# A change to a kernel

A Trainium2 kernel in Tile. Each change is traced through the code before it is run; then its result is given, and at the end why.

## The inputs

From the reference program:

~~~python
D_MODEL = 1024
BATCH = 1
SEQ = 256
DEPTH = 2
D_MIX = D_MODEL
SSD_INNER = D_MODEL // 2
SSD_HEAD_DIM = 64
SSD_HEADS = SSD_INNER // SSD_HEAD_DIM
SSD_GROUPS = 2
SSD_HEADS_PER_GROUP = SSD_HEADS // SSD_GROUPS
SSD_STATE = 64
SSD_CONV = 4
SSD_CHUNK = 128
SSD_CONV_DIM = SSD_INNER + 2 * SSD_GROUPS * SSD_STATE
DT_MIN = 0.001
DT_MAX = 0.1
MLA_HEADS = 4
MLA_Q_RANK = D_MODEL // 4
MLA_KV_RANK = D_MODEL // 8
MLA_NOPE = 64
MLA_ROPE = 32
MLA_V = 64
MLA_OUT = MLA_HEADS * MLA_V
MLA_SCALE = (MLA_NOPE + MLA_ROPE) ** -0.5
MLA_Q_BLOCK = 128
ROPE_THETA = 10000.0
GM_GROUPS = 4
GM_GROUP_DIM = 64
GM_WIDTH = GM_GROUPS * GM_GROUP_DIM
GM_CHUNK = 128
IN_SIZES = (SSD_INNER, SSD_INNER, SSD_GROUPS * SSD_STATE, SSD_GROUPS * SSD_STATE, SSD_HEADS,
            MLA_Q_RANK, MLA_KV_RANK, MLA_ROPE, GM_WIDTH, GM_WIDTH)
D_IN = sum(IN_SIZES)
D_FF = 2816
N_EXPERTS = 8
TOP_K = 2
DN_ALPHA = (2 * DEPTH) ** 0.25
DN_BETA = (8 * DEPTH) ** -0.25
LN_EPS = 1e-5
RMS_EPS = 1e-6
~~~

The reference program's inputs, by name, type and shape:

~~~text
x: float32 [1, 256, 1024]
c: float32 [1, 1024]
ln0_g: float32 [1024]
ln0_b: float32 [1024]
ada_w: float32 [2, 2, 1024, 3072]
ada_b: float32 [2, 2, 3072]
post_ln_g: float32 [2, 2, 1024]
post_ln_b: float32 [2, 2, 1024]
w_in: float32 [2, 1024, 2216]
ssd_conv_w: float32 [2, 4, 768]
ssd_conv_b: float32 [2, 768]
ssd_dt_bias: float32 [2, 8]
ssd_a_log: float32 [2, 8]
ssd_d: float32 [2, 8]
ssd_norm_w: float32 [2, 512]
mla_q_norm: float32 [2, 256]
mla_w_qb: float32 [2, 256, 384]
mla_kv_norm: float32 [2, 128]
mla_w_kvb: float32 [2, 128, 512]
gm_ln_g: float32 [2, 256]
gm_ln_b: float32 [2, 256]
gm_w_s: float32 [2, 4, 128, 128]
gm_b_s: float32 [2, 4, 128]
w_out: float32 [2, 1024, 1024]
ffn_w1: float32 [1, 1024, 2816]
ffn_w3: float32 [1, 1024, 2816]
ffn_w2: float32 [1, 2816, 1024]
moe_router: float32 [1, 1024, 8]
moe_w1: float32 [1, 8, 1024, 2816]
moe_w3: float32 [1, 8, 1024, 2816]
moe_w2: float32 [1, 8, 2816, 1024]
~~~

## The kernel

This version passes the check below. Parts that the changes do not touch are left out, as marked.

~~~python
import math
from contextlib import ExitStack
import numpy as np
import concourse.bass as bass
import concourse.tile as tile
from concourse import mybir
from concourse._compat import with_exitstack
F = mybir.dt.float32
FR = mybir.dt.float32r
BF = mybir.dt.bfloat16
I32 = mybir.dt.int32
AF = mybir.ActivationFunctionType
# ... lines 13 to 18 stand in the diff
NH = 8
FF = 2816
NE = 8
NCH = 33
ALPHA = 4.0 ** 0.25
LN_EPS = 1e-5
# ... lines 25 to 30 stand in the diff
R_CW, R_CB, R_D, R_NW, R_QN, R_KN, R_ADA, R_LN, R_END = 0, 24, 30, 34, 38, 40, 41, 73, 121
OUT_E = [6, 7, 4, 5, 0, 1, 2, 3]
@with_exitstack
def tile_decoder(ctx: ExitStack, tc: tile.TileContext, x_in, c_t, cst, prm, rows, lnrows, gateb, ada, w_in, w_out,
                 w_qb, w_kvb, w_s, b_s, router, ffn, moe, out, stop=99):
    nc = tc.nc
    pe, act, dve, pool, sp = nc.tensor, nc.scalar, nc.vector, nc.gpsimd, nc.sync
    cp = ctx.enter_context(tc.tile_pool(name="cp", bufs=1))
    ring = ctx.enter_context(tc.tile_pool(name="ring", bufs=6))
    spl = ctx.enter_context(tc.tile_pool(name="spl", bufs=4))
    xp = ctx.enter_context(tc.tile_pool(name="xp", bufs=1))
    gp = ctx.enter_context(tc.tile_pool(name="gp", bufs=2))
    acp = ctx.enter_context(tc.tile_pool(name="acp", bufs=4, space=bass.MemoryType.PSUM))
    phase = ctx.enter_context(ExitStack())
# ... lines 45 to 52 stand in the diff
        uid[0] += 1
        return f"{s}_{uid[0]}"
    def mmt(shape, dt=F):
        return mmp.tile(shape, dt, tag="mm", name=nm("mm"))
    def act_t(shape, dt=F):
        return acp.tile(shape, dt, tag="acc", name=nm("acc"))
    def f32(ap):
        return ap.bitcast(F)
    sc_t = cp.tile([P, KD], F, name="sc_t")
    sp.dma_start(sc_t, c_t)
    ident = cp.tile([P, P], F, name="ident")
    sp.dma_start(ident, cst[:, C_ID:C_ID + 128])
    prm_sb = cp.tile([P, 2, R_END], F, name="prm_sb")
    sp.dma_start(prm_sb, prm)
    x = xp.tile([P, 2, D], F, tag="x", name="x0")
    k_sb = cp.tile([P, C_END], F, name="k_sb")
    tri = k_sb[:, C_TRI:C_TRI + 256]
    triu = k_sb[:, C_TRI:C_TRI + 128]
    ones = k_sb[:, C_TRI + 128:C_TRI + 256]
    strict = k_sb[:, C_STRI:C_STRI + 128]
    rope = k_sb[:, C_ROPE:C_ROPE + 256]
    lk = k_sb[:, C_LK:C_LK + 128]
    sel = k_sb[:, C_SEL:C_SEL + 1]
    iota = k_sb[:, C_IOTA:C_IOTA + 128]
    gateb_sb = pa.tile([97, D], F, name="gateb_sb")
    sel_r = cp.tile([P, 1], FR, name="sel_r")
    mhalf = cp.tile([P, 1], F, name="mhalf")
    pool.memset(mhalf, -0.5)
    cs_rep = pa.tile([P, KD, 32], F, name="cs_rep")
    sil = cp.tile([P, KD], F, name="sil")
    act.activation(sil, sc_t, AF.Silu)
    dve.tensor_copy(cs_rep, sil[:, :, None].to_broadcast([P, KD, 32]))
    ident_bf = cp.tile([P, P], BF, name="ident_bf")
    neg_bf = pa.tile([P, 256], BF, name="neg_bf")
    ident_r = cp.tile([P, P], FR, name="ident_r")
    def late_consts():
        sp.dma_start(k_sb, cst[:, 128:])
        for i in range(4):
            sp.dma_start(gateb_sb[32 * i:32 * i + 1, :], gateb[i:i + 1, :])
        dve.tensor_copy(sel_r, sel)
        dve.tensor_copy(ident_bf, ident)
        dve.tensor_copy(neg_bf, k_sb[:, C_NEG:C_NEG + 256])
        dve.tensor_copy(ident_r, ident)
    def chunk(src):
        t = ring.tile([P, 2048], F, tag="w", name=nm("w"))
        sp.dma_start(t, src)
        return t
    nsplit = [0]
    def split(src, shape, pool_share=0):
        hi = spl.tile(shape, FR, tag="whi", name=nm("whi"))
        lo = spl.tile(shape, FR, tag="wlo", name=nm("wlo"))
        act.activation(hi, src, AF.Copy)
        nsplit[0] += 1
        eng = pool if pool_share and nsplit[0] % pool_share == 0 else dve
        eng.tensor_tensor(lo, src, f32(hi), op=OP.subtract)
        return hi, lo
    def mm3(out_ap, a, b, start, stop):
        (ah, al), (bh, bl) = a, b
        pe.matmul(out_ap, ah, bh, start=start, stop=False)
        pe.matmul(out_ap, ah, bl, start=False, stop=False)
        pe.matmul(out_ap, al, bh, start=False, stop=stop)
# ... lines 114 to 129 stand in the diff
            col = sm.tile([P, 4], F, tag="col", name=nm("col"))
            dve.tensor_reduce(col, pc[:, :, :, 0], axis=AX.X, op=OP.add)
            b0 = R_ADA + 16 * (i % 2) + 4 * j
            dve.scalar_tensor_tensor(ad.ss[:, 4 * j:4 * j + 4], col, 0.0 if j < 2 else 1.0,
                                     prm_sb[:, i // 2, b0:b0 + 4], op0=OP.add, op1=OP.add)
# ... lines 135 to 153 stand in the diff
    def fold(i, ad):
        g0 = R_LN + 16 * (i // 2)
        g, b = prm_sb[:, i % 2, g0:g0 + 8], prm_sb[:, i % 2, g0 + 8:g0 + 16]
        ad.sc = cp.tile([P, KD], F, name=f"sc{i}")
        ad.sh = cp.tile([P, KD], F, name=f"sh{i}")
        dve.tensor_tensor(ad.sc, ad.ss[:, 8:16], g, op=OP.mult)
        dve.tensor_tensor(ad.sh, ad.ss[:, 8:16], b, op=OP.mult)
        dve.tensor_tensor(ad.sh, ad.sh, ad.ss[:, 0:8], op=OP.add)
    def rstd(dst, var, eps, shape, scale=1.0):
        dve.tensor_scalar(dst, var, scale, eps, op0=OP.mult, op1=OP.add)
        pool.tensor_tensor(dst, dst, mhalf.to_broadcast(shape) if len(shape) == 2 else mhalf[:, :, None].to_broadcast(shape),
                           op=OP.pow)
    def ln_stats(r, width):
        n = (width + 511) // 512
        st = sm.tile([P, n, 6], F, tag="bnst", name=nm("bnst"))
        return st, [lambda u=u: dve.bn_stats(st[:, u, :], r[:, 512 * u:min(width, 512 * u + 512)]) for u in range(n)]
    def ln_finish(st):
        mv = sm.tile([P, 2], F, tag="mv", name=nm("mv"))
        dve.bn_aggr(mv, st)
        rs = sm.tile([P, 1], F, tag="rs", name=nm("rs"))
        rstd(rs, mv[:, 1:2], LN_EPS, [P, 1])
        return mv[:, 0:1], rs
    def normalise(r):
        st, steps = ln_stats(r, D)
        for f in steps:
            f()
        mu, rs = ln_finish(st)
        dve.tensor_scalar(r, r, mu, rs, op0=OP.subtract, op1=OP.mult)
# ... lines 182 to 185 left out
    def affine(x, i):
        t = ln_chunk(i)
        for u in range(2):
            pool.tensor_tensor(x[:, u, :], x[:, u, :], t[:, 0, :], op=OP.mult)
            pool.tensor_tensor(x[:, u, :], x[:, u, :], t[:, 1, :], op=OP.add)
# ... lines 191 to 196 left out
                t = tp.tile([P, 512], F, tag="t2", name=nm("res"))
# ... lines 198 to 204 left out
        tiles = [act_t([P, 2, T]) for _ in range(4)]
# ... lines 206 to 209 left out
    def modulated_t(tiles, ad):
        hhi = hp.tile([P, KD, T], FR, tag="hhi", name=nm("hhi"))
        hlo = hp.tile([P, KD, T], FR, tag="hlo", name=nm("hlo"))
        for q in range(4):
            tmp = wk.tile([P, 2, T], F, tag="t2", name=nm("htmp"))
            for u in range(2):
                k = 2 * q + u
                if u == 0:
                    act.activation(tmp[:, u, :], tiles[q][:, u, :], AF.Identity, bias=ad.sh[:, k:k + 1],
                                   scale=ad.sc[:, k:k + 1])
# ... lines 220 to 224 left out
        return hhi, hlo
    def mixer(l, x, tiles, ad, fill):
        fill = list(fill)
        def filler(n):
            for _ in range(min(n, len(fill))):
                fill.pop(0)()
        wq_sb = pa.tile([P, 2, 512], F, tag="wq", name=nm("wq"))
        wkv_sb = pa.tile([P, 512], F, tag="wkv", name=nm("wkv"))
        ws_sb = pa.tile([P, 4, P], F, tag="ws", name=nm("ws"))
        bs_sb = pa.tile([4, T], F, tag="bs", name=nm("bs"))
        rw = pa.tile([P, 528], F, tag="rw", name=nm("rw"))
        pr = prm_sb[:, l, :]
        def small():
            sp.dma_start(rw, rows[l:l + 1].to_broadcast([P, 528]))
            sp.dma_start(wkv_sb, w_kvb[l])
            sp.dma_start(wq_sb, w_qb[l])
            sp.dma_start(ws_sb, w_s[l])
            sp.dma_start(bs_sb, b_s[l])
            for g in range(4):
                pool.tensor_tensor(ws_sb[:, g, :], ws_sb[:, g, :], triu, op=OP.mult)
        hhi, hlo = modulated_t(tiles, ad)
        def proj(j):
            w = chunk(w_in[l, j]).rearrange("p (k c) -> p k c", k=KD)
            ps = mmt([P, 2, T])
            for u in range(2):
                wh, wl = split(w[:, :, u * P:u * P + P], [P, KD, P])
                for k in range(KD):
                    mm3(ps[:, u, :], (wh[:, k, :], wl[:, k, :]), (hhi[:, k, :], hlo[:, k, :]),
                        k == 0, k == KD - 1)
# ... lines 254 to 259 stand in the diff
                acc = wk.tile([P, T], F, tag="conv", name=nm("conv"))
                act.activation(acc, ps[:, u, :], AF.Identity, bias=pr[:, R_CB + cc:R_CB + cc + 1],
                               scale=pr[:, R_CW + 4 * cc + 3:R_CW + 4 * cc + 4])
                for s in range(1, 4):
                    wc = R_CW + 4 * cc + 3 - s
                    dve.scalar_tensor_tensor(acc[:, s:], ps[:, u, :T - s], pr[:, wc:wc + 1], acc[:, s:],
                                             op0=OP.mult, op1=OP.add)
                o = wk.tile([P, T], F, tag="xbc", name=nm("xbc"), bufs=6)
                act.activation(o, acc, AF.Silu)
                xbc.append(o)
        def rms_cols(src, groups, n, width):
            sq = wk.tile([P, groups * n, T], F, tag="q_all", name=nm("sq"), bufs=1)
            act.activation(sq, src, AF.Square)
            pss = mmt([P, groups, 2])
            for g in range(groups):
                for i in range(2):
                    for u in range(n):
                        pe.matmul(pss[:, g, i:i + 1], sq[:, g * n + u, i * P:i * P + P], ones[:, 0:1],
                                  start=(u == 0), stop=(u == n - 1))
            rs = sm.tile([P, groups, 2], F, tag="rsc", name=nm("rsc"))
            rstd(rs, pss, RMS_EPS, [P, groups, 2], scale=1.0 / width)
            return rs
        def row_bcast(cols):
            pb = mmt([P, T])
            for i in range(2):
                dg = wk.tile([P, P], F, tag="diag", name=nm("diag"))
# ... lines 286 to 350 stand in the diff
            py = act_t([P, T])
# ... lines 352 to 370 stand in the diff
                dve.tensor_scalar(pr_t[:, P:], pr_t[:, P:], sums[:, 1:2], None, op0=OP.mult)
                pt = mmt([P, 384])
                for u3 in range(3):
                    pe.transpose(pt[:, u3 * P:u3 * P + P], pr_t[:, u3 * P:u3 * P + P], ident)
                pt_sb = wk.tile([P, 384], F, tag="t15", name=nm("pt_sb"), bufs=4)
# ... lines 376 to 383 stand in the diff
        def zgate(j):
            psz = proj(4 + j)
            o = wk.tile([P, 2, T], F, tag="zs", name=nm("zs"))
            act.activation(o, psz, AF.Silu)
            zs.append(o)
# ... lines 389 to 512 stand in the diff
        po = [act_t([P, 512]) for _ in range(4)]
        last = []
        def out_mm(n, e, whl, i):
            wh, wl = whl
            ts = slice(i * P, i * P + P)
            for hf in range(2):
                hs = slice(512 * hf, 512 * hf + 512)
                mm3(po[2 * i + hf], (yhi[:, e, ts], ylo[:, e, ts]), (wh[:, hs], wl[:, hs]), n == 0, n == 7)
        for j in range(4):
            w = chunk(w_out[l, j]).rearrange("p (e c) -> p e c", e=2)
            e0 = OUT_E[2 * j]
            act.activation(yhi[:, e0:e0 + 2, :], yt[:, e0:e0 + 2, :], AF.Copy)
            dve.tensor_tensor(ylo[:, e0:e0 + 2, :], yt[:, e0:e0 + 2, :], f32(yhi)[:, e0:e0 + 2, :], op=OP.subtract)
            whl = [split(w[:, u, :], [P, D]) for u in range(2)]
            order = [(u, i) for u in range(2) for i in range(2)] if j < 3 else [(u, i) for i in range(2) for u in range(2)]
            for u, i in order:
                out_mm(2 * j + u, e0 + u, whl[u], i)
        return residual(x, ad, lambda i, hf: po[2 * i + hf], wk)
    def dense(x, tiles, ad, fill):
        fill = list(fill)
        hhi, hlo = modulated_t(tiles, ad)
        po = [act_t([P, 512]) for _ in range(4)]
        pend = None
        def second(pj, gh, gl, w2):
            whl = [split(w2[:, u, :], [P, D]) for u in range(2)]
            order = [(u, i) for u in range(2) for i in range(2)] if pj < 10 else [(u, i) for i in range(2) for u in range(2)]
            for u, i in order:
                wh, wl = whl[u]
                for hf in range(2):
                    ts, hs = slice(i * P, i * P + P), slice(512 * hf, 512 * hf + 512)
# ... lines 543 to 559 left out
            gh = wk.tile([P, 2, T], FR, tag="xdt", name=nm("gh"))
            gl = wk.tile([P, 2, T], FR, tag="g2", name=nm("gl"))
# ... lines 562 to 572 left out
    def moe_mixer(x, tiles, ad, mp, xtp):
# ... lines 574 to 598 left out
        mx = mp.tile([P, 2], F, name="lmx")
        dve.tensor_reduce(mx, lg, axis=AX.X, op=OP.max)
# ... lines 601 to 758 left out
        with tc.If(over > CAP):
            with tc.For_i(0, NE) as ei:
# ... lines 761 to 765 left out
                    pk = sm.tile(s3, F, tag="pk", name=nm("pk"))
# ... lines 767 to 788 left out
                for b in range(6):
# ... lines 790 to 810 left out
                    for q in range(nf // 2):
                        w = chunk_of(n).rearrange("p (k c) -> p k c", k=2)
                        n += 1
                        for u in range(2):
                            j = 2 * q + u
                            for hf in range(2):
                                pe.matmul(po[hf], th[:, j, :], w[:, u, 512 * hf:512 * hf + 512],
                                          start=(b == 0 and j == 0), stop=(b == 5 and j == 1))
                o2 = mp.tile([P, D], F, tag="ol", name="o2")
                for hf in range(2):
                    dve.tensor_copy(o2[:, 512 * hf:512 * hf + 512], po[hf])
                for i in range(2):
                    pt = act_t([P, P])
                    pe.transpose(pt, h2[:, i, :], ident)
                    ht2 = mp.tile([P, P], F, tag="tl", name=nm("ht2"), bufs=2)
                    dve.tensor_copy(ht2, pt)
                    for hf in range(2):
                        hs = slice(512 * hf, 512 * hf + 512)
                        ps = mmt([P, 512])
                        pe.matmul(ps, ht2, o2[:, hs], start=True, stop=True)
                        dve.scalar_tensor_tensor(yacc[:, i, hs], ps, own[2][:, i:i + 1], yacc[:, i, hs],
                                                 op0=OP.mult, op1=OP.add)
        x = residual(x, ad, lambda i, hf: yacc[:, i, 512 * hf:512 * hf + 512], sm)
        t = ln_chunk(4)
        for u in range(2):
            dve.tensor_tensor(x[:, u, :], x[:, u, :], t[:, 0, :], op=OP.mult)
            dve.tensor_tensor(x[:, u, :], x[:, u, :], t[:, 1, :], op=OP.add)
        return x
    ads = [ada_new(0)]
    steps = ada_steps(0, ads[0], 0, 4, True)
    steps[0]()
    for i in range(2):
        sp.dma_start(x[:, i, :], x_in[i * P:i * P + P, :])
        normalise(x[:, i, :])
    for f in steps[1:]:
# ... lines 846 to 868 stand in the diff
    phase.close()
    mmp = phase.enter_context(tc.tile_pool(name="mmpb", bufs=4, space=bass.MemoryType.PSUM))
    sm = phase.enter_context(tc.tile_pool(name="smb", bufs=3))
    mp = phase.enter_context(tc.tile_pool(name="mp", bufs=1))
    xtp = phase.enter_context(tc.tile_pool(name="xtp", bufs=2))
    x = moe_mixer(x, tiles, ads[3], mp, xtp)
    for i in range(2):
        sp.dma_start(out[i * P:i * P + P, :], x[:, i, :])
def _consts():
# ... lines 878 to 917 left out
    ada, w_in, w_out = [], [], []
# ... lines 919 to 925 left out
        for cc in range(6):
# ... lines 927 to 941 left out
        z, xs, bm, cm, dtw, ql, kv, kpe, gu, gv = np.split(
            w, np.cumsum([512, 512, 128, 128, 8, 256, 128, 32, 256])[:9], axis=1)
        mix = np.concatenate([dtw, np.zeros((D, 56), np.float32), kpe, kpe[:, sw]], axis=1)
        w_in.append(np.stack(_chunks(np.concatenate([xs, bm, cm, kv, mix, z, ql, gu, gv], axis=1))))
# ... lines 946 to 967 left out
        t2 = _rowchunks(g["moe_w2"][0, e])
# ... lines 969 to 983 left out
def kernel(**inputs):
# ... lines 985 to 989 left out
    for name in _NAMES:
        a = lay[name]
        arrays[f"in_{name}_dram"] = a
        args.append(nc.dram_tensor(f"in_{name}_dram", a.shape, mybir.dt.from_np(a.dtype), kind="ExternalInput").ap())
    args.append(nc.dram_tensor("out_0_dram", (T, D), F, kind="ExternalOutput").ap())
# ... lines 995 to 998 left out
~~~

## The check

Each version is built for the chip and then run in the instruction-level simulator with its race detector on. The run must end, and the outputs must be finite and agree with the reference within bounds. A version can fail by a data race, a semaphore race, a deadlock, NaN or inf, wrong values, a read of memory that it has not written, or a refusal by the build. The simulator fills memory that was never written with NaN and refuses most reads of bytes that still belong to an earlier tile. Tile gives a tile its slot at its first write; tiles of one tag take their slots in the order in which the code first writes them, while other ready work may be reordered; a deadlock over slots is found when the kernel is built. The race detector takes semaphore waits and drains, with what follows from them, as order. Queue order serves between TensorE's matmuls and transposes, except in the row-tile case below; on another engine it does not order a compute instruction's write after an earlier compute instruction's read, whatever the distance. It also counts as data races, when nothing orders them, two engines on one PSUM bank and 32-partition quadrant, reads included; two matmuls from different row tiles of one tiling mode into one bank and quadrant; and two Pool instructions in which different Q7 cores both read or both write the same 16 partitions, the cores being counted from each operand's start partition. A wait on an engine's compute instruction covers its earlier compute instructions. Most reads of SBUF or PSUM bytes last written under another tensor's name are refused, padding included.

## Change 1, to the kernel above

~~~diff
--- before.py
+++ after.py
@@ -13,6 +13,11 @@
 OP = mybir.AluOpType
 AX = mybir.AxisListType
 P = 128
+B1, B2 = 2, 3
+ORDER = [
+    "P3 X0 C X1 DT X2 QP KVN DEC XDT CB KK V QT Z0 Z1 GV GU S0 A0 S1 S2 A1 S3 Y0 Y1 GM RMS F F F F F F F F".split(),
+    "P3 X0 C X1 DT X2 QP KVN DEC XDT CB KK V QT Z0 Z1 GV GU S0 A0 S1 S2 A1 S3 Y0 Y1 GM RMS F F F F F F F F".split(),
+]
 T = 256
 D = 1024
 KD = 8
@@ -25,6 +30,10 @@
 RMS_EPS = 1e-6
 SC = 96.0 ** -0.5
 CAP = 128
+ORDER = [
+    "P3 X0 C X1 DT X2 QP KVN DEC XDT CB KK V QT Z0 Z1 GV GU S0 A0 S1 S2 A1 S3 Y0 Y1 GM RMS F F F F F F F F".split(),
+    "P3 X0 C X1 DT X2 QP KVN DEC XDT CB KK V QT Z0 Z1 GV GU S0 A0 S1 S2 A1 S3 Y0 Y1 GM RMS F F F F F F F F".split(),
+]
 C_TRI, C_NEG, C_NEGQ, C_ROPE, C_LK, C_SEL, C_IOTA, C_STRI, C_BS, C_LT, C_END = (
     0, 256, 384, 512, 768, 896, 897, 1025, 1153, 1409, 1473)
 C_ID = 0
@@ -45,8 +54,7 @@
     hp = phase.enter_context(tc.tile_pool(name="hp", bufs=1))
     wk = phase.enter_context(tc.tile_pool(name="wk", bufs=2))
     sm = phase.enter_context(tc.tile_pool(name="sm", bufs=3))
-    mmp = phase.enter_context(tc.tile_pool(name="mmp", bufs=3, space=bass.MemoryType.PSUM))
-    adp = phase.enter_context(tc.tile_pool(name="adp", bufs=1, space=bass.MemoryType.PSUM))
+    mmp = phase.enter_context(tc.tile_pool(name="mmp", bufs=4, space=bass.MemoryType.PSUM))
     pa = phase.enter_context(tc.tile_pool(name="pa", bufs=1))
     uid = [0]
     def nm(s):
@@ -114,16 +122,16 @@
     class Ada:
         pass
     def ada_unit(i, j, ad, first=False):
-        pt = mmt if first else (lambda shape: adp.tile(shape, F, tag="ad", name=nm("ad")))
+        pt = mmt
         ps = pt([P, 512])
         for r in range(2):
             w = chunk(ada[i, 2 * j + r]).rearrange("p (k c) -> p k c", k=4)
             for g in range(4):
                 pe.matmul(ps[32 * g:32 * g + 32, :], cs_rep[:, 4 * r + g, :], w[:, g, :], start=(r == 0),
                           stop=(r == 1), tile_position=(0, 32 * g))
-        row = sm.tile([P, 512], F, tag="row", name=nm("row"), bufs=1)
-        dve.tensor_copy(row, ps)
         if j < 4:
+            row = sm.tile([P, 512], F, tag="row", name=nm("row"), bufs=1)
+            act.activation(row, ps, AF.Copy)
             pc = pt([P, 4, 4, 32])
             for u in range(4):
                 pe.transpose(pc[:, u, :, :].rearrange("p g r -> p (g r)"), row[:, u * 128:u * 128 + 128], ident)
@@ -135,19 +143,21 @@
         else:
             jj = j - 4
             g = 32 * i
-            dve.tensor_tensor(row[g:g + 1, :], row[g:g + 1, :], gateb_sb[g:g + 1, jj * 512:jj * 512 + 512], op=OP.add)
-            rh = spl.tile([P, 512], FR, tag="whi", name=nm("rh"))
-            rl = spl.tile([P, 512], FR, tag="wlo", name=nm("rl"))
-            act.activation(rh, row, AF.Copy)
-            dve.tensor_tensor(rl, row, f32(rh), op=OP.subtract)
+            dve.tensor_tensor(ps[g:g + 1, :], ps[g:g + 1, :], gateb_sb[g:g + 1, jj * 512:jj * 512 + 512], op=OP.add)
+            rh = wk.tile([P, 512], FR, tag="t2", name=nm("rh"))
+            rl = wk.tile([P, 512], FR, tag="t2", name=nm("rl"))
+            act.activation(rh, ps, AF.Copy)
+            dve.tensor_tensor(rl, ps, f32(rh), op=OP.subtract)
             pb = pt([P, 512])
             pe.matmul(pb, sel_r.to_broadcast([P, P]), rh, start=True, stop=False)
             pe.matmul(pb, sel_r.to_broadcast([P, P]), rl, start=False, stop=True)
-            dve.tensor_scalar(ad.gate[:, jj * 512:jj * 512 + 512], pb, 1.0, None, op0=OP.add)
+            if ad.gate is None:
+                ad.gate = gp.tile([P, D], F, tag="gate", name=nm("gate"))
+            act.activation(ad.gate[:, jj * 512:jj * 512 + 512], pb, AF.Identity, bias=1.0)
     def ada_new(i):
         ad = Ada()
         ad.ss = cp.tile([P, 16], F, name=f"ss{i}")
-        ad.gate = gp.tile([P, D], F, tag="gate", name=f"gate{i}")
+        ad.gate = None
         return ad
     def ada_steps(i, ad, lo=0, hi=6, first=False):
         return [lambda j=j: ada_unit(i, j, ad, first) for j in range(lo, hi)]
@@ -254,6 +264,7 @@
             return ps
         yt = wk.tile([P, KD, T], F, tag="yt", name=nm("yt"), bufs=1)
         xbc = []
+        m = Ada()
         def conv(ps, j):
             for u in range(2):
                 cc = 2 * j + u
@@ -286,65 +297,23 @@
                 dve.tensor_scalar(dg, ident, cols[:, i:i + 1], None, op0=OP.mult)
                 pe.matmul(pb[:, i * P:i * P + P], ones, dg, start=True, stop=True)
             return pb
-        ps3 = proj(3)
-        if l == 0:
-            late_consts()
-        small()
-        dtr = sm.tile([8, T], F, tag="dtr", name=nm("dtr"), bufs=1)
-        act.activation(dtr, ps3[0:8, 1, :], AF.Copy)
-        u_t = wk.tile([P, T], F, tag="u_t", name=nm("u_t"), bufs=1)
-        dve.tensor_tensor(u_t[64:128, :], ps3[64:128, 1, :], rope[64:128, :], op=OP.mult)
-        kvn = wk.tile([P, T], F, tag="kvn", name=nm("kvn"), bufs=1)
-        act.activation(kvn, ps3[:, 0, :], AF.Copy)
-        pdt = mmt([P, 2, NH])
-        for i in range(2):
-            pe.transpose(pdt[:, i, :], dtr[:, i * P:i * P + P], ident[0:8, 0:8])
-        u_dt = sm.tile([P, 2, NH], F, tag="udt", name=nm("udt"))
-        dve.tensor_tensor(u_dt, pdt, rw[:, None, 0:8].to_broadcast([P, 2, NH]), op=OP.add)
-        nab = sm.tile([P, 2, NH], F, tag="nab", name=nm("nab"))
-        dve.scalar_tensor_tensor(nab, u_dt, -1.0, u_dt, op0=OP.mult, op1=OP.min)
-        ex = sm.tile([P, 2, NH], F, tag="ex", name=nm("ex"))
-        act.activation(ex, nab, AF.Exp)
-        ah = sm.tile([P, NH], F, tag="ah", name=nm("ah"))
-        act.activation(ah, rw[:, 8:16], AF.Exp)
-        w1 = sm.tile([P, 2, NH], F, tag="w1", name=nm("w1"))
-        dve.tensor_scalar(w1, ex, 1.0, None, op0=OP.add)
-        lnw = sm.tile([P, 2, NH], F, tag="lnw", name=nm("lnw"))
-        act.activation(lnw, w1, AF.Ln)
-        dd = sm.tile([P, 2, NH], F, tag="dd", name=nm("dd"))
-        dve.tensor_scalar(dd, w1, -1.0, None, op0=OP.add)
-        z0 = sm.tile([P, 2, NH], F, tag="z0", name=nm("z0"))
-        dve.tensor_scalar(z0, dd, 0.0, None, op0=OP.is_equal)
-        dve.tensor_tensor(lnw, lnw, z0, op=OP.add)
-        dve.tensor_tensor(dd, dd, z0, op=OP.add)
-        dve.reciprocal(dd, dd)
-        dve.tensor_tensor(lnw, lnw, dd, op=OP.mult)
-        dve.tensor_tensor(lnw, lnw, ex, op=OP.mult)
-        dt = sm.tile([P, 2, NH], F, tag="dt", name=nm("dt"))
-        dve.scalar_tensor_tensor(dt, u_dt, 0.0, lnw, op0=OP.max, op1=OP.add)
-        a_t = sm.tile([P, 2, NH], F, tag="a_t", name=nm("a_t"))
-        dve.scalar_tensor_tensor(a_t, dt, -1.0, ah[:, None, :].to_broadcast([P, 2, NH]), op0=OP.mult, op1=OP.mult)
-        conv(proj(0), 0)
-        conv(proj(1), 1)
-        conv(proj(2), 2)
-        bt, ct = xbc[4], xbc[5]
         def ssd_pair(cc):
             py = act_t([P, T])
             for u in range(2):
                 h = 2 * cc + u
                 pd = mmt([P, 384])
                 hsel = ident_r[0:8, h:h + 1].to_broadcast([8, P])
-                pe.matmul(pd, hsel, ct_hi, start=True, stop=False)
-                pe.matmul(pd, hsel, ct_lo, start=False, stop=False)
+                pe.matmul(pd, hsel, m.ct_hi, start=True, stop=False)
+                pe.matmul(pd, hsel, m.ct_lo, start=False, stop=False)
                 pe.matmul(pd[:, 0:P], ident_bf, neg_bf[:, 0:P], start=False, stop=False)
                 pe.matmul(pd[:, 256:384], ident_bf, neg_bf[:, 0:P], start=False, stop=True)
                 e = wk.tile([P, 384], F, tag="t15", name=nm("dec"), bufs=4)
-                act.activation(e[:, 0:256], pd[:, 0:256], AF.Exp, bias=nacs[:, 0, h:h + 1])
-                act.activation(e[:, 256:384], pd[:, 256:384], AF.Exp, bias=nacs[:, 1, h:h + 1])
-                dve.tensor_tensor(e, cb[h // 4], e, op=OP.mult)
+                act.activation(e[:, 0:256], pd[:, 0:256], AF.Exp, bias=m.nacs[:, 0, h:h + 1])
+                act.activation(e[:, 256:384], pd[:, 256:384], AF.Exp, bias=m.nacs[:, 1, h:h + 1])
+                dve.tensor_tensor(e, m.cb[h // 4], e, op=OP.mult)
                 po = py[64 * u:64 * u + 64, :]
-                pe.matmul(po, xdt[0][:, h, :], e[:, 0:256], start=True, stop=False, tile_position=(0, 64 * u))
-                pe.matmul(po[:, P:], xdt[1][:, h, :], e[:, 256:384], start=False, stop=True,
+                pe.matmul(po, m.xdt[0][:, h, :], e[:, 0:256], start=True, stop=False, tile_position=(0, 64 * u))
+                pe.matmul(po[:, P:], m.xdt[1][:, h, :], e[:, 256:384], start=False, stop=True,
                           tile_position=(0, 64 * u))
             dve.scalar_tensor_tensor(yt[:, cc, :], xbc[cc], pr[:, R_D + cc:R_D + cc + 1], py, op0=OP.mult, op1=OP.add)
         def attend(hh):
@@ -352,19 +321,19 @@
             for u in range(2):
                 h = 2 * hh + u
                 pss = mmt([P, 384])
-                pe.matmul(pss[:, 0:P], q_all[:, h, 0:P], k_all[:, h, 0:P], start=True, stop=False)
+                pe.matmul(pss[:, 0:P], m.q_all[:, h, 0:P], m.k_all[:, h, 0:P], start=True, stop=False)
                 pe.matmul(pss[:, 0:P], ident_bf, neg_bf[:, P:], start=False, stop=True)
-                pe.matmul(pss[:, P:], q_all[:, h, P:], k_all[:, h, :], start=True, stop=False)
+                pe.matmul(pss[:, P:], m.q_all[:, h, P:], m.k_all[:, h, :], start=True, stop=False)
                 pe.matmul(pss[:, 256:], ident_bf, neg_bf[:, P:], start=False, stop=True)
                 mx = sm.tile([P, 2], F, tag="mx", name=nm("mx"))
                 dve.tensor_reduce(mx[:, 0:1], pss[:, 0:P], axis=AX.X, op=OP.max)
                 dve.tensor_reduce(mx[:, 1:2], pss[:, P:], axis=AX.X, op=OP.max)
-                dve.scalar_tensor_tensor(mx, mx, -1.0, qsc, op0=OP.mult, op1=OP.mult)
+                dve.scalar_tensor_tensor(mx, mx, -1.0, m.qsc, op0=OP.mult, op1=OP.mult)
                 pr_t = wk.tile([P, 384], F, tag="t15", name=nm("prob"), bufs=4)
                 sums = sm.tile([P, 2], F, tag="sums", name=nm("sums"))
-                act.activation(pr_t[:, 0:P], pss[:, 0:P], AF.Exp, bias=mx[:, 0:1], scale=qsc[:, 0:1],
+                act.activation(pr_t[:, 0:P], pss[:, 0:P], AF.Exp, bias=mx[:, 0:1], scale=m.qsc[:, 0:1],
                                accum_out=sums[:, 0:1])
-                act.activation(pr_t[:, P:], pss[:, P:], AF.Exp, bias=mx[:, 1:2], scale=qsc[:, 1:2],
+                act.activation(pr_t[:, P:], pss[:, P:], AF.Exp, bias=mx[:, 1:2], scale=m.qsc[:, 1:2],
                                accum_out=sums[:, 1:2])
                 dve.reciprocal(sums, sums)
                 dve.tensor_scalar(pr_t[:, 0:P], pr_t[:, 0:P], sums[:, 0:1], None, op0=OP.mult)
@@ -376,8 +345,8 @@
                 act.activation(pt_sb, pt, AF.Copy)
                 po = py[64 * u:64 * u + 64, :]
                 hs = slice(64 * h, 64 * h + 64)
-                pe.matmul(po, v_sb[:, 0, hs], pt_sb[:, 0:256], start=True, stop=False, tile_position=(0, 64 * u))
-                pe.matmul(po[:, P:], v_sb[:, 1, hs], pt_sb[:, 256:], start=False, stop=True,
+                pe.matmul(po, m.v_sb[:, 0, hs], pt_sb[:, 0:256], start=True, stop=False, tile_position=(0, 64 * u))
+                pe.matmul(po[:, P:], m.v_sb[:, 1, hs], pt_sb[:, 256:], start=False, stop=True,
                           tile_position=(0, 64 * u))
             dve.tensor_copy(yt[:, 4 + hh, :], py)
         zs = []
@@ -389,124 +358,173 @@
         def gate_y(j):
             y2 = yt[:, 2 * j:2 * j + 2, :]
             dve.tensor_tensor(y2, y2, zs[j], op=OP.mult)
-        zgate(0)
-        zgate(1)
-        w = chunk(w_in[l, 8]).rearrange("p (k c) -> p k c", k=KD)
-        ps8 = mmt([P, 2, T])
-        whl = [split(w[:, 4 * u:4 * u + 4, :], [P, 4, T]) for u in range(2)]
-        for i in range(2):
-            for k in range(KD):
-                wh, wl = whl[k // 4]
-                ts = slice(i * P, i * P + P)
-                mm3(ps8[:, i, :], (hhi[:, k, ts], hlo[:, k, ts]), (wh[:, k % 4, :], wl[:, k % 4, :]),
-                    k == 0, k == KD - 1)
-        gv = wk.tile([P, 2, T], F, tag="g2", name=nm("gv"))
-        act.activation(gv, ps8, AF.Gelu)
-        for i in range(2):
-            st, steps = ln_stats(gv[:, i, :], 256)
-            steps[0]()
-            mu, rs = ln_finish(st)
-            dve.scalar_tensor_tensor(gv[:, i, :], gv[:, i, :], mu, rw[:, 16:272], op0=OP.subtract, op1=OP.mult)
-            dve.scalar_tensor_tensor(gv[:, i, :], gv[:, i, :], rs, rw[:, 272:528], op0=OP.mult, op1=OP.add)
-        ps7 = proj(7)
-        gu = wk.tile([P, 2, T], F, tag="g2", name=nm("gu"))
-        act.activation(gu, ps7, AF.Gelu)
-        ps6 = proj(6)
-        qn = wk.tile([P, 2, T], F, tag="qn", name=nm("qn"), bufs=1)
-        for u in range(2):
-            act.activation(qn[:, u, :], ps6[:, u, :], AF.Copy, scale=pr[:, R_QN + u:R_QN + u + 1])
-        kvr = row_bcast(rms_cols(kvn[:, None, :], 1, 1, 128)[:, 0, :])
-        dve.scalar_tensor_tensor(kvn, kvn, pr[:, R_KN:R_KN + 1], kvr, op0=OP.mult, op1=OP.mult)
-        pcs = mmt([P, 2, NH])
-        pe.matmul(pcs[:, 0, :], triu, a_t[:, 0, :], start=True, stop=True)
-        pe.matmul(pcs[:, 1, :], ones, a_t[:, 0, :], start=True, stop=False)
-        pe.matmul(pcs[:, 1, :], triu, a_t[:, 1, :], start=False, stop=True)
-        nacs = sm.tile([P, 2, NH], F, tag="nacs", name=nm("nacs"))
-        dve.tensor_scalar(nacs, pcs, -1.0, None, op0=OP.mult)
-        pct = mmt([8, T])
-        pe.matmul(pct, a_t[:, 0, :], tri, start=True, stop=False)
-        pe.matmul(pct[:, P:], a_t[:, 1, :], triu, start=False, stop=True)
-        ct_hi = sm.tile([8, 384], FR, tag="ct_hi", name=nm("ct_hi"), bufs=1)
-        ct_lo = sm.tile([8, 384], FR, tag="ct_lo", name=nm("ct_lo"), bufs=1)
-        for a, src in ((slice(0, 256), pct), (slice(256, 384), pct[:, P:])):
-            act.activation(ct_hi[:, a], src, AF.Copy)
-            dve.tensor_tensor(ct_lo[:, a], src, f32(ct_hi)[:, a], op=OP.subtract)
-        xdt = []
-        for i in range(2):
-            px = mmt([P, NH, 64])
-            for cc in range(4):
-                pe.transpose(px[:, 2 * cc:2 * cc + 2, :].rearrange("p a b -> p (a b)"),
-                             xbc[cc][:, i * P:i * P + P], ident)
-            o = wk.tile([P, NH, 64], F, tag="xdt", name=nm("xdt"))
-            dve.tensor_tensor(o, px, dt[:, i, :, None].to_broadcast([P, NH, 64]), op=OP.mult)
-            xdt.append(o)
-        cb = []
-        for g in range(2):
-            gp = slice(64 * g, 64 * g + 64)
-            pcb = mmt([P, 384])
-            pe.matmul(pcb[:, 0:256], bt[gp, 0:P], ct[gp, :], start=True, stop=True)
-            pe.matmul(pcb[:, 256:384], bt[gp, P:], ct[gp, P:], start=True, stop=True)
-            o = wk.tile([P, 384], F, tag="cb", name=nm("cb"))
-            act.activation(o, pcb, AF.Copy)
-            cb.append(o)
-        k_all = wk.tile([P, 4, T], F, tag="k_all", name=nm("k_all"), bufs=1)
-        pkr = mmt([P, T])
-        pe.matmul(pkr, lk[64:128, :], u_t[64:128, :], start=True, stop=True)
-        dve.tensor_copy(k_all[64:128, :, :], pkr[64:128, None, :].to_broadcast([64, 4, T]))
-        for hh in range(2):
-            pk = mmt([64, 2, T])
+        def b_P3():
+            m.ps3 = proj(3)
+            m.dtr = sm.tile([8, T], F, tag="dtr", name=nm("dtr"), bufs=1)
+            act.activation(m.dtr, m.ps3[0:8, 1, :], AF.Copy)
+            m.u_t = wk.tile([P, T], F, tag="u_t", name=nm("u_t"), bufs=1)
+            dve.tensor_tensor(m.u_t[64:128, :], m.ps3[64:128, 1, :], rope[64:128, :], op=OP.mult)
+            m.kvn = wk.tile([P, T], F, tag="kvn", name=nm("kvn"), bufs=1)
+            act.activation(m.kvn, m.ps3[:, 0, :], AF.Copy)
+        def b_DT():
+            pdt = mmt([P, 2, NH])
+            for i in range(2):
+                pe.transpose(pdt[:, i, :], m.dtr[:, i * P:i * P + P], ident[0:8, 0:8])
+            u_dt = sm.tile([P, 2, NH], F, tag="udt", name=nm("udt"))
+            dve.tensor_tensor(u_dt, pdt, rw[:, None, 0:8].to_broadcast([P, 2, NH]), op=OP.add)
+            nab = sm.tile([P, 2, NH], F, tag="nab", name=nm("nab"))
+            dve.scalar_tensor_tensor(nab, u_dt, -1.0, u_dt, op0=OP.mult, op1=OP.min)
+            ex = sm.tile([P, 2, NH], F, tag="ex", name=nm("ex"))
+            act.activation(ex, nab, AF.Exp)
+            ah = sm.tile([P, NH], F, tag="ah", name=nm("ah"))
+            act.activation(ah, rw[:, 8:16], AF.Exp)
+            w1 = sm.tile([P, 2, NH], F, tag="w1", name=nm("w1"))
+            dve.tensor_scalar(w1, ex, 1.0, None, op0=OP.add)
+            lnw = sm.tile([P, 2, NH], F, tag="lnw", name=nm("lnw"))
+            act.activation(lnw, w1, AF.Ln)
+            dd = sm.tile([P, 2, NH], F, tag="dd", name=nm("dd"))
+            dve.tensor_scalar(dd, w1, -1.0, None, op0=OP.add)
+            z0 = sm.tile([P, 2, NH], F, tag="z0", name=nm("z0"))
+            dve.tensor_scalar(z0, dd, 0.0, None, op0=OP.is_equal)
+            dve.tensor_tensor(lnw, lnw, z0, op=OP.add)
+            dve.tensor_tensor(dd, dd, z0, op=OP.add)
+            dve.reciprocal(dd, dd)
+            dve.tensor_tensor(lnw, lnw, dd, op=OP.mult)
+            dve.tensor_tensor(lnw, lnw, ex, op=OP.mult)
+            m.dt = sm.tile([P, 2, NH], F, tag="dt", name=nm("dt"))
+            dve.scalar_tensor_tensor(m.dt, u_dt, 0.0, lnw, op0=OP.max, op1=OP.add)
+            m.a_t = sm.tile([P, 2, NH], F, tag="a_t", name=nm("a_t"))
+            dve.scalar_tensor_tensor(m.a_t, m.dt, -1.0, ah[:, None, :].to_broadcast([P, 2, NH]), op0=OP.mult, op1=OP.mult)
+        def b_KVN():
+            kvr = row_bcast(rms_cols(m.kvn[:, None, :], 1, 1, 128)[:, 0, :])
+            dve.scalar_tensor_tensor(m.kvn, m.kvn, pr[:, R_KN:R_KN + 1], kvr, op0=OP.mult, op1=OP.mult)
+        def b_DEC():
+            pcs = mmt([P, 2, NH])
+            pe.matmul(pcs[:, 0, :], triu, m.a_t[:, 0, :], start=True, stop=True)
+            pe.matmul(pcs[:, 1, :], ones, m.a_t[:, 0, :], start=True, stop=False)
+            pe.matmul(pcs[:, 1, :], triu, m.a_t[:, 1, :], start=False, stop=True)
+            m.nacs = sm.tile([P, 2, NH], F, tag="nacs", name=nm("nacs"))
+            dve.tensor_scalar(m.nacs, pcs, -1.0, None, op0=OP.mult)
+            pct = mmt([8, T])
+            pe.matmul(pct, m.a_t[:, 0, :], tri, start=True, stop=False)
+            pe.matmul(pct[:, P:], m.a_t[:, 1, :], triu, start=False, stop=True)
+            m.ct_hi = sm.tile([8, 384], FR, tag="ct_hi", name=nm("ct_hi"), bufs=1)
+            m.ct_lo = sm.tile([8, 384], FR, tag="ct_lo", name=nm("ct_lo"), bufs=1)
+            for a, src in ((slice(0, 256), pct), (slice(256, 384), pct[:, P:])):
+                act.activation(m.ct_hi[:, a], src, AF.Copy)
+                dve.tensor_tensor(m.ct_lo[:, a], src, f32(m.ct_hi)[:, a], op=OP.subtract)
+        def b_XDT():
+            m.xdt = []
+            for i in range(2):
+                px = mmt([P, NH, 64])
+                for cc in range(4):
+                    pe.transpose(px[:, 2 * cc:2 * cc + 2, :].rearrange("p a b -> p (a b)"),
+                                 xbc[cc][:, i * P:i * P + P], ident)
+                o = wk.tile([P, NH, 64], F, tag="xdt", name=nm("xdt"))
+                dve.tensor_tensor(o, px, m.dt[:, i, :, None].to_broadcast([P, NH, 64]), op=OP.mult)
+                m.xdt.append(o)
+        def b_CB():
+            m.cb = []
+            for g in range(2):
+                gp = slice(64 * g, 64 * g + 64)
+                pcb = mmt([P, 384])
+                pe.matmul(pcb[:, 0:256], m.bt[gp, 0:P], m.ct[gp, :], start=True, stop=True)
+                pe.matmul(pcb[:, 256:384], m.bt[gp, P:], m.ct[gp, P:], start=True, stop=True)
+                o = wk.tile([P, 384], F, tag="cb", name=nm("cb"))
+                act.activation(o, pcb, AF.Copy)
+                m.cb.append(o)
+        def b_KK():
+            m.k_all = wk.tile([P, 4, T], F, tag="k_all", name=nm("k_all"), bufs=1)
+            pkr = mmt([P, T])
+            pe.matmul(pkr, lk[64:128, :], m.u_t[64:128, :], start=True, stop=True)
+            dve.tensor_copy(m.k_all[64:128, :, :], pkr[64:128, None, :].to_broadcast([64, 4, T]))
+            for hh in range(2):
+                pk = mmt([64, 2, T])
+                for u in range(2):
+                    h = 2 * hh + u
+                    pe.matmul(pk[:, u, :], wkv_sb[:, h * 64:h * 64 + 64], m.kvn, start=True, stop=True)
+                act.activation(m.k_all[0:64, 2 * hh:2 * hh + 2, :], pk, AF.Copy)
+        def b_V():
+            m.v_sb = wk.tile([P, 2, T], F, tag="v_sb", name=nm("v_sb"), bufs=1)
+            pv = mmt([P, 2, T])
+            for i in range(2):
+                pe.matmul(pv[:, i, :], m.kvn[:, i * P:i * P + P], wkv_sb[:, 256:512], start=True, stop=True)
+            act.activation(m.v_sb, pv, AF.Copy)
+        def b_QP():
+            m.ps6 = proj(6)
+            m.qn = wk.tile([P, 2, T], F, tag="qn", name=nm("qn"), bufs=1)
             for u in range(2):
-                h = 2 * hh + u
-                pe.matmul(pk[:, u, :], wkv_sb[:, h * 64:h * 64 + 64], kvn, start=True, stop=True)
-            act.activation(k_all[0:64, 2 * hh:2 * hh + 2, :], pk, AF.Copy)
-        v_sb = wk.tile([P, 2, T], F, tag="v_sb", name=nm("v_sb"), bufs=1)
-        pv = mmt([P, 2, T])
-        for i in range(2):
-            pe.matmul(pv[:, i, :], kvn[:, i * P:i * P + P], wkv_sb[:, 256:512], start=True, stop=True)
-        act.activation(v_sb, pv, AF.Copy)
-        qrs = rms_cols(ps6, 1, 2, 256)[:, 0, :]
-        qsc = sm.tile([P, 2], F, tag="qsc", name=nm("qsc"))
-        dve.tensor_scalar(qsc, qrs, SC, None, op0=OP.mult)
-        q_all = wk.tile([P, 4, T], F, tag="q_all", name=nm("q_all"), bufs=1)
-        for hh in range(2):
-            pq = mmt([P, 2, T])
-            for u in range(2):
-                h = 2 * hh + u
-                for r in range(2):
-                    pe.matmul(pq[:, u, :], wq_sb[:, r, h * P:h * P + P], qn[:, r, :], start=(r == 0), stop=(r == 1))
-            act.activation(q_all[0:64, 2 * hh:2 * hh + 2, :], pq[0:64], AF.Copy)
-            dve.tensor_tensor(q_all[64:128, 2 * hh:2 * hh + 2, :], pq[64:128],
-                              rope[64:128, None, :].to_broadcast([64, 2, T]), op=OP.mult)
-        ssd_pair(0)
-        filler(1)
-        attend(0)
-        filler(1)
-        ssd_pair(1)
-        filler(1)
-        ssd_pair(2)
-        filler(1)
-        attend(1)
-        filler(1)
-        ssd_pair(3)
-        filler(1)
-        gate_y(0)
-        gate_y(1)
-        grs = rms_cols(yt[:, 0:4, :], 2, 2, 256)
-        for g in range(2):
-            rs = row_bcast(grs[:, g, :])
-            for u in range(2):
-                cc = 2 * g + u
-                dve.scalar_tensor_tensor(yt[:, cc, :], yt[:, cc, :], pr[:, R_NW + cc:R_NW + cc + 1], rs,
-                                         op0=OP.mult, op1=OP.mult)
-        for pr2 in range(2):
-            py = mmt([P, T])
-            pe.matmul(py, k_sb[0:4, C_BS + P * pr2:C_BS + P * pr2 + P], bs_sb, start=True, stop=False)
+                act.activation(m.qn[:, u, :], m.ps6[:, u, :], AF.Copy, scale=pr[:, R_QN + u:R_QN + u + 1])
+        def b_QT():
+            qrs = rms_cols(m.ps6, 1, 2, 256)[:, 0, :]
+            m.qsc = sm.tile([P, 2], F, tag="qsc", name=nm("qsc"))
+            dve.tensor_scalar(m.qsc, qrs, SC, None, op0=OP.mult)
+            m.q_all = wk.tile([P, 4, T], F, tag="q_all", name=nm("q_all"), bufs=1)
+            for hh in range(2):
+                pq = mmt([P, 2, T])
+                for u in range(2):
+                    h = 2 * hh + u
+                    for r in range(2):
+                        pe.matmul(pq[:, u, :], wq_sb[:, r, h * P:h * P + P], m.qn[:, r, :], start=(r == 0), stop=(r == 1))
+                act.activation(m.q_all[0:64, 2 * hh:2 * hh + 2, :], pq[0:64], AF.Copy)
+                dve.tensor_tensor(m.q_all[64:128, 2 * hh:2 * hh + 2, :], pq[64:128],
+                                  rope[64:128, None, :].to_broadcast([64, 2, T]), op=OP.mult)
+        def b_GV():
+            w = chunk(w_in[l, 8]).rearrange("p (k c) -> p k c", k=KD)
+            ps8 = mmt([P, 2, T])
+            whl = [split(w[:, 4 * u:4 * u + 4, :], [P, 4, T]) for u in range(2)]
             for i in range(2):
+                for k in range(KD):
+                    wh, wl = whl[k // 4]
+                    ts = slice(i * P, i * P + P)
+                    mm3(ps8[:, i, :], (hhi[:, k, ts], hlo[:, k, ts]), (wh[:, k % 4, :], wl[:, k % 4, :]),
+                        k == 0, k == KD - 1)
+            m.gv = wk.tile([P, 2, T], F, tag="g2", name=nm("gv"))
+            act.activation(m.gv, ps8, AF.Gelu)
+            for i in range(2):
+                st, steps = ln_stats(m.gv[:, i, :], 256)
+                steps[0]()
+                mu, rs = ln_finish(st)
+                dve.scalar_tensor_tensor(m.gv[:, i, :], m.gv[:, i, :], mu, rw[:, 16:272], op0=OP.subtract, op1=OP.mult)
+                dve.scalar_tensor_tensor(m.gv[:, i, :], m.gv[:, i, :], rs, rw[:, 272:528], op0=OP.mult, op1=OP.add)
+        def b_GU():
+            ps7 = proj(7)
+            m.gu = wk.tile([P, 2, T], F, tag="g2", name=nm("gu"))
+            act.activation(m.gu, ps7, AF.Gelu)
+        def b_RMS():
+            m.grs = rms_cols(yt[:, 0:4, :], 2, 2, 256)
+            for g in range(2):
+                rs = row_bcast(m.grs[:, g, :])
                 for u in range(2):
-                    g = 2 * pr2 + u
-                    pe.matmul(py[64 * u:64 * u + 64, i * P:i * P + P], gv[:, i, g * 64:g * 64 + 64], ws_sb[:, g, :],
-                              start=False, stop=(i == 1), tile_position=(0, 64 * u))
-            dve.tensor_tensor(yt[:, 6 + pr2, :], py, gu[:, pr2, :], op=OP.mult)
+                    cc = 2 * g + u
+                    dve.scalar_tensor_tensor(yt[:, cc, :], yt[:, cc, :], pr[:, R_NW + cc:R_NW + cc + 1], rs,
+                                             op0=OP.mult, op1=OP.mult)
+        def b_GM():
+            for pr2 in range(2):
+                py = mmt([P, T])
+                pe.matmul(py, k_sb[0:4, C_BS + P * pr2:C_BS + P * pr2 + P], bs_sb, start=True, stop=False)
+                for i in range(2):
+                    for u in range(2):
+                        g = 2 * pr2 + u
+                        pe.matmul(py[64 * u:64 * u + 64, i * P:i * P + P], m.gv[:, i, g * 64:g * 64 + 64], ws_sb[:, g, :],
+                                  start=False, stop=(i == 1), tile_position=(0, 64 * u))
+                dve.tensor_tensor(yt[:, 6 + pr2, :], py, m.gu[:, pr2, :], op=OP.mult)
+        def b_conv(j):
+            conv(proj(j), j)
+            if j == 2:
+                m.bt, m.ct = xbc[4], xbc[5]
+        def b_const():
+            if l == 0:
+                late_consts()
+            small()
+        todo = {"C": b_const, "P3": b_P3, "DT": b_DT, "X0": lambda: b_conv(0), "X1": lambda: b_conv(1),
+                "X2": lambda: b_conv(2), "KVN": b_KVN, "DEC": b_DEC, "XDT": b_XDT, "CB": b_CB, "KK": b_KK, "V": b_V,
+                "QP": b_QP, "QT": b_QT, "Z0": lambda: zgate(0), "Z1": lambda: zgate(1), "GV": b_GV, "GU": b_GU,
+                "S0": lambda: ssd_pair(0), "S1": lambda: ssd_pair(1), "S2": lambda: ssd_pair(2),
+                "S3": lambda: ssd_pair(3), "A0": lambda: attend(0), "A1": lambda: attend(1), "GM": b_GM,
+                "Y0": lambda: gate_y(0), "Y1": lambda: gate_y(1), "RMS": b_RMS, "F": lambda: filler(1)}
+        for name in ORDER[l]:
+            todo[name]()
         filler(99)
         yhi = hp.tile([P, KD, T], FR, tag="hhi", name=nm("yhi"))
         ylo = hp.tile([P, KD, T], FR, tag="hlo", name=nm("ylo"))
@@ -846,23 +864,25 @@
         f()
     fold(0, ads[0])
     tiles = transposed(x)
-    ads.append(ada_new(1))
     def done():
         affine(x, stop)
         sp.dma_start(out.rearrange("(i p) d -> p i d", p=P), x)
-    def rest(i, lo=0):
-        return ada_steps(i, ads[i], lo) + [lambda: fold(i, ads[i])]
-    x = mixer(0, x, tiles, ads[0], ada_steps(0, ads[0], 4) + rest(1) + [lambda x=x: affine(x, 0)])
+    def units(i, lo, hi):
+        return ada_steps(i, ads[i], lo, hi) + ([lambda: fold(i, ads[i])] if hi == 4 else [])
+    ads += [ada_new(i) for i in range(1, 4)]
+    x = mixer(0, x, tiles, ads[0], units(0, 4, 6) + units(1, 0, 4) + [lambda: affine(x, 0)])
     if stop == 1:
         return done()
     tiles = transposed(x)
-    ads.append(ada_new(2))
-    x = dense(x, tiles, ads[1], [lambda x=x: affine(x, 1)] + rest(2))
+    for f in units(1, 4, 6) + units(2, 0, B1):
+        f()
+    x = dense(x, tiles, ads[1], units(2, B1, 4) + units(2, 4, 6) + [lambda: affine(x, 1)])
     if stop == 2:
         return done()
     tiles = transposed(x)
-    ads.append(ada_new(3))
-    x = mixer(1, x, tiles, ads[2], rest(3) + [lambda x=x: affine(x, 2)])
+    for f in units(3, 0, B2):
+        f()
+    x = mixer(1, x, tiles, ads[2], units(3, B2, 4) + units(3, 4, 6) + [lambda: affine(x, 2)])
     if stop == 3:
         return done()
     tiles = transposed(x)
~~~

### Trace

1. The hunks, in order.
 - Constants: `B1, B2 = 2, 3` and a per-layer `ORDER` list, defined twice with equal text.
 - Pools: `adp` (1 PSUM bank) goes and `mmp` rises from 3 to 4 bufs.
 - `ada_unit`: `pt = mmt`; `row` only for j < 4, copied on ScalarE. For j ≥ 4 the gate row is added in place in PSUM `ps`. `rh`/`rl` move from `spl` `whi`/`wlo` to `wk` tag `t2`. `ad.gate` becomes lazy and is written on ScalarE.
 - `mixer`: `m = Ada()` holds shared tiles. The straight-line body becomes functions `b_P3`, `b_DT` and so on.
 - `late_consts()` and `small()` move into `b_const`, named "C", and `ORDER[l]` drives the calls.
 - Driver: `units` replaces `rest`. All `ada_new` calls come before mixer 0, and units of i = 1, 2, 3 are split across phases.

2. PSUM banks. `acp` has 4 bufs and `mmp` 4, each tile one bank: `[P, 512]` fp32 is 2048 bytes and `[P, 2, T]` is 2048 bytes. 4 + 4 = 8 banks, and the Trainium skill's PSUM page gives 8 per partition. The old sum was 4 + 3 + 1 = 8. Closed.

3. In-place add on `ps`. `dve.tensor_tensor(ps[g:g + 1, :], ps[g:g + 1, :], gateb_sb[g:g + 1, ...])` has one PSUM input and one SBUF input, both at partition g = 32·i: 0, 32, 64, 96. `gateb_sb` has 97 rows, so row 96 exists. The output is fp32. Do all 128 rows of `ps` hold data before `rh` reads them? The g loop writes 0:32, 32:64, 64:96 and 96:128, each with `start=(r == 0)` on its own quadrant. Yes. ScalarE then reads `ps` for `rh`, and VectorE reads it after `rh` because `rl` needs `f32(rh)`. Closed.

4. Tag `t2` in `wk`, 2 bufs. `rh` and `rl` are `[P, 512]` at 4 bytes, 2048 bytes, the same as `htmp` `[P, 2, T]`. Is a `t2` tile held across an ada unit? `htmp` is last used in `modulated_t`, before any unit in `mixer`. `rh` and `rl` are released by the two `pb` matmuls, and those wait for no later `t2` tile. `residual` also takes `t2`; its loop is partly left out, but in `mixer` it follows `filler(99)`. Closed for `mixer`. The place of the fillers in `dense` is left out.

5. Lazy gate. `ad.gate` is taken from `gp` at j = 4 and reused at j = 5. Inside `b_CB`, `gp = slice(...)` is local to that function, so the pool seen by `ada_unit` is untouched. Gate 0 is filled by `units(0, 4, 6)` through "F", before `residual`. Two bufs cover gate 0 and gate 1. Closed. `act.activation(..., AF.Identity, bias=1.0)` uses a constant bias, which the ScalarE page of the Trainium skill allows as an immediate.

6. Late binding in `lambda: affine(x, 0)`. The outer `x` is rebound only when `mixer` returns, and `filler(99)` empties the list before that. The lambda therefore sees the old `x`. Closed.

7. `ps6` lives from "QP" to "QT" in `mmp`, with KVN, DEC, XDT, CB, KK and V between. Can it block the 4 slots for ever? Its last reader is the Square into tag `q_all` (1 buf), which waits only for KVN's `sq` to be released by KVN's `pss` matmuls. The matmuls of DEC to V take mm slots and release them through copies that do not need `ps6`. Three other slots turn over meanwhile. No cycle.

8. Now the order within mixer 0: `"P3 X0 C X1 DT X2 QP KVN ..."`. Trip 1 is "P3", trip 2 is "X0", trip 3 is "C". What does each early block read?
 - "P3" calls `proj(3)`: `w_in`, `hhi` and `hlo`, all produced.
 - `act.activation(m.dtr, m.ps3[0:8, 1, :], AF.Copy)`: fine.
 - `dve.tensor_tensor(m.u_t[64:128, :], m.ps3[64:128, 1, :], rope[64:128, :], op=OP.mult)`: reads `rope`.
 - `m.kvn` comes from `ps3` only.
 - "X0" uses `proj(0)` and `pr`, a view of `prm_sb` loaded at the top: fine.

9. Who writes `rope`? `rope = k_sb[:, C_ROPE:C_ROPE + 256]`, columns 512 to 767 of `k_sb`. The printed writer of `k_sb` is `sp.dma_start(k_sb, cst[:, 128:])` in `late_consts()`. Does anything call it earlier? The old body ran `ps3 = proj(3)`, then `if l == 0: late_consts()`, then `small()`, and only then the multiply into `u_t`. The new body calls it in `b_const`, trip 3. The driver before mixer 0 runs `steps`, `normalise`, `fold(0, ads[0])` and `transposed(x)`. The printed parts of these touch `prm_sb`, `ident`, `cs_rep` and `mhalf`, not `k_sb`. Parts of `transposed` and `modulated_t` are left out, but the passing code needed its `late_consts()` call in `mixer`.

10. Could reordering save it? Tile derives dependencies from the code's access order. When the multiply is traced, `k_sb` has no earlier write, so it gets no read-after-write edge. The later DMA becomes the dependent side, a write after a read, and must follow the multiply. So on every schedule the multiply precedes the load. As a tile gets its slot at its first write, the read even names a tile that has no slot yet. It is a read of unwritten memory, not a race.

11. Other readers in layer 0. "DT" reads `rw`, written by `small()` in "C", earlier. "DEC" reads `triu`, `ones` and `tri`; "KK" reads `lk`; `ssd_pair` reads `neg_bf` and `ident_r`; "F" reads `sel_r` and `gateb_sb`. All come after "C". KVN's `ones[:, 0:1]` is after it too. In layer 1 `k_sb` is already loaded, so "P3" there reads valid bytes. `small()` also multiplies `ws_sb` by `triu` after the load. The fault is confined to `rope` in layer 0's "P3".

12. Weighing. The certain fault is the read of `rope[64:128, :]` by `b_P3` in layer 0, ahead of the only printed write of `k_sb`. If execution went on, NaN would pass through `u_t`, `pkr` and `k_all` into the attention, but the unwritten read itself is met first. A build refusal over the tile's missing slot is the nearest alternative. Slots, banks, gate and filler order showed no competing fault. The forecast is a read of memory never written.

Verdict before the run: it reads memory that it has not written, or goes out of bounds (chance of passing: 3 in 100).

### Result

The version read memory that it had not written, or went out of bounds.

~~~text
RuntimeError: Attempt to read data for sbuf tensor k_sb_95 (id: 10) accessed memory that's uninitialized
~~~

## Trying a fix

Step 9 found this fault: `k_sb_95` in the message is `k_sb`, whose view `rope` `b_P3` reads in layer 0 before `late_consts()`. The repair puts that load back between `proj(3)` and the multiply, keeping `ORDER`; the other printed reads of these constants already follow "C".

~~~diff
--- before.py
+++ after.py
@@ -361,4 +361,6 @@
         def b_P3():
             m.ps3 = proj(3)
+            if l == 0:
+                late_consts()
             m.dtr = sm.tile([8, T], F, tag="dtr", name=nm("dtr"), bufs=1)
             act.activation(m.dtr, m.ps3[0:8, 1, :], AF.Copy)
@@ -515,6 +517,4 @@
                 m.bt, m.ct = xbc[4], xbc[5]
         def b_const():
-            if l == 0:
-                late_consts()
             small()
         todo = {"C": b_const, "P3": b_P3, "DT": b_DT, "X0": lambda: b_conv(0), "X1": lambda: b_conv(1),
~~~

`late_consts()` now writes `k_sb` before `rope` is read, as in the passing kernel, and still before `small()` uses `triu`. It takes no tile from a rotating tag, so slot counts stay. The remaining risk is a second fault behind the first: the in-place add in PSUM, the `t2` tiles, or the fillers in the left-out part of `dense`, where `affine(x, 1)` now stands last. None is visible in the printed lines. Chance of passing: 82 in 100.

The patched version passed the check.

The run confirms that the patched version passes the check; it was not run on a chip. The patch cures the fault: the read of `rope` now follows the load. It gives up part of the change, since `ORDER` no longer places `late_consts()`, which "P3" now issues in layer 0. Another place would be the list itself, with "C" put ahead of "P3" in layer 0 (not run). Neither hunk was tested alone.

## Why change 1 failed

The deciding rule is the check's own: most reads of memory never written are refused, and the multiply's read of `rope` is one of them. Tile orders accesses as the code traces them, so a load traced after the read can only follow it, and no wait repairs that. Before the change, the straight-line body protected the multiply: `late_consts()` ran directly after `ps3 = proj(3)` and ahead of it.

A chip would be harmed too: by the code, the rope factor would be whatever bytes SBUF held, so layer 0's keys would be wrong (not run).

The trace in hindsight. Steps 8 to 10 decided it, and they hold on the early read and on the order of the later DMA.

The result settles step 12's doubt about a build refusal: the kernel was built, and the read was refused when it ran. The remark in step 10 that the read "names a tile that has no slot yet" was a guess about the builder's handling, which the verdict did not need. Step 9 leaned on left-out parts of `transposed` and `modulated_t`; the message agrees that nothing there loads the tile before the read.

The patched version passed, so no second fault that the check sees stood behind the first, which bears out the steps that found no competing fault in banks, slots, gate and fillers.

To carry over. When a straight-line body is cut into blocks run from an order list, find for each block the load behind every constant view it reads, and check that the load is traced before the first read: ahead of the list, in an earlier block, or earlier in the same block.
